# Two-layer backbone with HGRN and retention mixing, gated feed-forward, final norm

A Trainium2 kernel in Tile, and a series of changes to it. Each change is traced through the code, then its result is given.

Each of two layers runs `mixer`, `w_out` and `ffn` as Python generators over 640 tokens in five blocks of 128, and `run` interleaves them with side lanes between yields. Each weight product of `ws`, `as_` and `as2` is made of three float32r matmuls from a high and a low part, accumulated in `ps` tiles of 1024 fp32. `Stream` loads weight slices by DMA, splits them on ScalarE and VectorE, and hands them out by their place in the list that `slots` returns. `x_add` adds the gated result to the residual `x` and leaves a sum of squares per column block in `ssq`, which `rstd` later sums into the norm's scale. Data dependencies and slot reuse among tiles are tracked from the order of the code.

## The inputs

The reference program's inputs, by name, type and shape:

~~~text
x_prompt: float32 [1, 128, 1024]
x_sample: float32 [1, 512, 1024]
state_hgrn: float32 [1, 2, 2, 4, 128, 128]
state_ret: float32 [1, 2, 2, 4, 128, 128]
c: float32 [1, 1024]
c_ctx: float32 [1024]
ada_w: float32 [2, 1024, 6144]
ada_b: float32 [2, 6144]
norm_mix: float32 [2, 1024]
norm_ffn: float32 [2, 1024]
w_in: float32 [2, 1024, 4608]
hgrn_lb_logits: float32 [2, 2, 512]
hgrn_norm: float32 [2, 512]
ret_decay_logit: float32 [2, 2, 4]
ret_norm: float32 [2, 512]
w_out: float32 [2, 1024, 1024]
w_up: float32 [2, 1024, 5632]
w_down: float32 [2, 2816, 1024]
norm_final: float32 [1024]
~~~

## The kernel

This version passes the check below. Parts that the changes do not touch are left out, as marked.

~~~python
import math
from contextlib import ExitStack
import numpy as np
import concourse.bass as bass
import concourse.tile as tile
from concourse import mybir
from concourse._compat import with_exitstack
F32 = mybir.dt.float32
F32R = mybir.dt.float32r
I32 = mybir.dt.int32
AF = mybir.ActivationFunctionType
ALU = mybir.AluOpType
AX = mybir.AxisListType
P = 128
DM = 1024
KT = DM // P
NT = 5
TOK = NT * P
HALF = TOK // 2
DEPTH = 2
NH = 4
DIN = 9 * 512
DFF = 2816
NF = DFF // P
EPS = 1e-6
FLOOR = 1e-12
OFF = {n: i * 512 for i, n in enumerate(["qa", "zf", "zb", "ia", "ga", "qb", "kb", "vb", "gb"])}
RAW_BUFS = 3
W_BUFS = 4
B_BUFS = 13
CH = (11, 11)
LATE = "r2"
LIM = (1, 1)
ORDER = ["h0", "a0", "h1", "b0", "r0", "h2", "r1", "a1", "b1", "r2", "h3", "r3"]
LAG = (5.3, 4.0)
ACC0 = -25.0
ACC1 = -25.0
Q_TAB = 2.6
KD = 2
FAST = (0, 1, 3)
CUT = 256
OUT_ORDER = [(2, 0), (3, 0), (2, 1), (3, 1), (2, 2), (2, 3), (2, 4), (3, 2), (3, 3), (3, 4)]
Q_SCAN = 2.65
Q_ADA = (3.0, 2.0, 4.0)
ADP_BUFS = 2
def view(t, off, dims):
    return bass.AP(t.tensor, t.offset + off, [list(t.ap[0])] + [list(d) for d in dims])
class Stream:
    def __init__(self, net, slots):
        self.net, self.slots = net, slots
        self.loaded = self.split = self.used = 0
        self.raw, self.ready = {}, {}
    def load(self):
        src, kk, nn = self.slots[self.loaded]
        raw = self.net.rawp.tile([P, 1024], F32, tag="raw", name="raw")
        self.net.nc.sync.dma_start(out=raw[:, :kk * nn].rearrange("p (k n) -> p k n", k=kk), in_=src)
        self.raw[self.loaded] = (raw, kk, nn)
        self.loaded += 1
    def cut(self):
        net, nc = self.net, self.net.nc
        raw, kk, nn = self.raw.pop(self.split)
        n = kk * nn
        hi = net.whp.tile([P, 1024], F32R, tag="wh", name="wh")
        lo = net.wlp.tile([P, 1024], F32R, tag="wl", name="wl")
        nc.scalar.copy(hi[:, :n], raw[:, :n])
        nc.vector.tensor_tensor(lo[:, :n], raw[:, :n], hi[:, :n].bitcast(F32), op=ALU.subtract)
        self.ready[self.split] = (hi[:, :n].rearrange("p (k n) -> p k n", k=kk),
                                  lo[:, :n].rearrange("p (k n) -> p k n", k=kk))
        self.split += 1
    def pump(self):
        while True:
            if self.split < self.loaded and self.split < self.used + W_BUFS:
                self.cut()
            elif self.loaded < len(self.slots) and self.loaded < self.split + RAW_BUFS:
                self.load()
            else:
                return
    def get(self, i):
        assert i < self.split, (i, self.split)
        return self.ready.pop(i)
    def take(self, n):
        return [self.get(self.used + j) for j in range(n)]
    def done(self, n=1, pump=True):
        self.used += n
        if pump:
            self.pump()
class Net:
    def __init__(self, ctx, tc, a, o):
        self.tc, self.nc, self.a, self.o = tc, tc.nc, a, o
        pool = lambda n, b, **k: ctx.enter_context(tc.tile_pool(name=n, bufs=b, **k))
# ... lines 91 to 107 left out
    def B(self, name, dt=F32):
        return self.Bp.tile([P, 1280], dt, tag="B", name=name)
    def ON(self, name, dt=F32):
        return self.onp.tile([P, 1280], dt, tag="on", name=name)
    def ps(self, name):
        return self.psp.tile([P, 1024], F32, tag="ps", name=name)
    def sm(self, name, n):
        return self.smp.tile([P, n], F32, tag="sm%d" % n, name=name)
    def run(self, main, quanta):
        for cost in main:
            self.clock += cost
            while self.pend and self.pend[0][0] <= self.clock:
                self.flush1()
            for lane, q in quanta.items():
                self.acc[lane] = self.acc.get(lane, 0.0) + cost
                while self.acc[lane] >= q:
                    self.acc[lane] -= q
                    self.step(lane)
    def step(self, lane):
        lst = self.lane[lane]
        if lst:
            try:
                next(lst[0][1])
            except StopIteration:
                self.finished.add(lst.pop(0)[0])
    def finish(self, lane, *names):
        lst = self.lane[lane]
        while any(n not in self.finished for n in names):
            self.step(lane)
    def drain(self, lane):
        lst = self.lane[lane]
        while lst:
            self.step(lane)
    def setup(self):
        nc, a = self.nc, self.a
        C = self.const
        self.x = C.tile([P, NT, DM], F32, name="x")
        self.ident = C.tile([P, P], F32, name="ident")
        self.onesr = C.tile([P, P], F32R, name="onesr")
        self.mask = C.tile([P, 5, P], I32, name="mask")
        self.rope = C.tile([P, 2, 512], F32, name="rope")
        self.ncol = C.tile([P, 8], F32, name="ncol")
        self.Dm = C.tile([P, DEPTH, NH, P], F32, name="Dm")
        self.cols = C.tile([P, 64], F32, name="cols")
        self.adab = C.tile([P, 96], F32, name="adab")
        self.lbc = C.tile([P, 2, 8], F32, name="lbc")
        self.oml = C.tile([P, 2, 8], F32, name="oml")
        self.gt = C.tile([P, 5, 16], F32, name="gt")
        self.hp = C.tile([P, 16], F32, name="hp")
        self.ep = C.tile([P, 16], F32, name="ep")
        self.ssq = C.tile([P, NT, 4], F32, name="ssq")
        self.modc = C.tile([P, DEPTH, 2, 2, 2, 8], F32, name="modc")
# ... lines 160 to 177 left out
        self.lgx = C.tile([P, 16], F32, name="lgx")
# ... lines 179 to 182 left out
        self.sTt = C.tile([P, 16], F32, name="sTt")
# ... lines 184 to 188 left out
        self.sel = C.tile([P, 2], F32, name="sel")
        nc.vector.tensor_tensor(self.sel, self.ident[:, 0:2], self.ident[:, 2:4], op=ALU.add)
    def setup_cols(self):
        nc, R1 = self.nc, self.R1
        pt = self.ps("pt")
        nc.tensor.transpose(pt[:, :64], R1[:64, :P], self.ident[:64, :64])
        nc.tensor.transpose(pt[:, 128:224], R1[:96, P:2 * P], self.ident[:96, :96])
        nc.vector.tensor_copy(self.cols, pt[:, :64])
        nc.vector.tensor_copy(self.adab, pt[:, 128:224])
    def setup_lb(self):
        nc = self.nc
        V = nc.vector
        L0, L1 = self.cols[:, 48:56], self.cols[:, 56:64]
        m = self.sm("m", 8)
        V.tensor_tensor(m, L0, L1, op=ALU.max)
        d = self.sm("d", 16)
        V.tensor_tensor(d[:, :8], L0, m, op=ALU.subtract)
        V.tensor_tensor(d[:, 8:], L1, m, op=ALU.subtract)
        e = self.sm("e", 16)
        nc.gpsimd.tensor_tensor(e, self.ep, d, op=ALU.pow)
        return lambda: self.setup_lb2(e)
    def setup_lb2(self, e):
        V = self.nc.vector
# ... lines 212 to 222 left out
    def ret_tables(self):
        nc, a = self.nc, self.a
        V = nc.vector
        lgx, dtri = self.lgx, self.ON("dtri")
        nc.scalar.dma_start(out=dtri[:, :512], in_=a["dtri"])
        onef = self.adp.tile([P, 512], F32, tag="ad", name="onef")
# ... lines 229 to 242 left out
        lg = self.const.tile([P, 16], F32, name="lg")
        w = self.const.tile([P, 3, 16], F32, name="w")
        V.tensor_tensor(w[:, 0], z, z, op=ALU.mult)
        K = 9
# ... lines 247 to 270 left out
    def pin(self, ins):
        return self.tc.keep_in_program_order(ins)
    def load_x(self, t):
        a = self.a
        src = a["x_prompt"].rearrange("b t d -> (b t) d") if t == 0 else \
            a["x_sample"].rearrange("b (n p) d -> (b n) p d", p=P)[t - 1]
        self.nc.sync.dma_start(out=self.x[:, t], in_=src)
    def mod_fin(self, l, m):
        V = self.nc.vector
        base = 48 * l + 24 * m
        for c in range(2):
            G, S = self.modc[:, l, m, 0, c], self.modc[:, l, m, 1, c]
            V.tensor_tensor(S, S, self.adab[:, base:base + 8], op=ALU.add)
            V.tensor_tensor(G, G, self.adab[:, base + 8:base + 16], op=ALU.add)
            ng = self.cols[:, 16 * m + 8 * l:16 * m + 8 * l + 8]
            V.scalar_tensor_tensor(G, G, 1.0, ng, op0=ALU.add, op1=ALU.mult)
    def ada_first(self):
        nc, a = self.nc, self.a
        V = nc.vector
        raws, xn, rs, xt = [], {}, {}, {}
        def load(i):
            col = (1 - i % 2) * 1024 + (i // 2) * 512
            for j in range(4):
                w = self.B("adw")
                nc.sync.dma_start(out=w[:, :1024].rearrange("p (k n) -> p k n", k=2),
                                  in_=a["ada_w"][0, 2 * j * P:(2 * j + 2) * P, col:col + 512].rearrange(
                                      "(k p) n -> p k n", p=P))
                raws.append(w)
        pr, pc, row, cuts = {}, {}, {}, {}
        def cut(i, j):
            w = raws[4 * i + j]
            if i < 2 or j == 2:
                hi, lo = self.whp.tile([P, 1024], F32R, tag="wh", name="ahi"), \
                    self.wlp.tile([P, 1024], F32R, tag="wl", name="alo")
            else:
                hi, lo = self.ON("ahi", F32R)[:, :1024], self.ON("alo", F32R)[:, :1024]
            nc.scalar.copy(hi, w[:, :1024])
            V.tensor_tensor(lo, w[:, :1024], hi.bitcast(F32), op=ALU.subtract)
            cuts[i, j] = hi, lo
        def mm(i, j0, j1):
            if j0 == 0:
                pr[i] = self.ps("pr")
            for k in range(2 * j0, 2 * j1):
                sl = slice(k % 2 * 512, k % 2 * 512 + 512)
                if i in FAST:
                    for n, wv in enumerate(cuts[i, k // 2]):
                        nc.tensor.matmul(pr[i][:, :512], self.srv[:, k], wv[:, sl],
                                         start=k == 0 and n == 0, stop=k == KT - 1 and n == 1)
                else:
                    nc.tensor.matmul(pr[i][:2, :512], self.sT[:, :, k], raws[4 * i + k // 2][:, sl],
                                     start=k == 0, stop=k == KT - 1)
            if j1 == 4:
                nr = 4 if i in FAST else 2
                row[i] = self.adp.tile([P, 512], F32, tag="ad", name="row")
                nc.scalar.copy(row[i][:nr, :512], pr[i][:nr, :512])
        def rt(i):
            nr = 4 if i in FAST else 2
            pc[i] = self.ps("pc")
            for q in range(4):
                nc.tensor.matmul(pc[i][:, 2 * q:2 * q + 2], row[i][:nr, q * P:(q + 1) * P], self.sel[:nr],
                                 start=True, stop=True)
        def fin(i):
            k0 = i // 2 * 4
            dst = self.modc[:, 0, 0, i % 2, :, k0:k0 + 4]
            bias = self.adab[:, 8 * (1 - i % 2) + k0:8 * (1 - i % 2) + k0 + 4]
            V.tensor_tensor(dst, pc[i][:, :8].rearrange("p (k c) -> p c k", c=2),
                            bias.unsqueeze(1).to_broadcast([P, 2, 4]), op=ALU.add)
            if i % 2 == 0:
                V.scalar_tensor_tensor(dst, dst, 1.0, self.cols[:, k0:k0 + 4].unsqueeze(1).to_broadcast([P, 2, 4]),
                                       op0=ALU.add, op1=ALU.mult)
        def sq(t):
            xn[t] = self.ON("xn")
            self.sq(t, 0, DM, 0, xn[t])
            rs[t] = self.rstd(t, 1)
        def xs(t):
            V.tensor_scalar(xn[t][:, :DM], self.x[:, t], rs[t], None, op0=ALU.mult)
        def tr(t):
            xt[t] = self.norm_b(t, xn[t])
        def xc(t):
            pt, xt[t] = xt[t], self.B("xt")
            nc.scalar.copy(xt[t][:, :DM], pt)
        def views(t, hf):
            k0 = 4 * hf
            return (xt[t][:, :DM].rearrange("p (k n) -> p k n", k=KT)[:, k0:k0 + 4],
                    *(self.hT[:, d, k0:k0 + 4, t * P:(t + 1) * P] for d in range(2)))
        def full(t, hf, kd=KD):
            k0, c = 4 * hf, 0 if t == 0 else 1
            f, hi, lo = views(t, hf)
            G, S = (self.modc[:, 0, 0, w, c, k0:k0 + 4] for w in range(2))
            for k in range(4):
                if k >= kd:
                    nc.scalar.activation(f[:, k], f[:, k], AF.Identity, bias=S[:, k:k + 1], scale=G[:, k:k + 1])
                else:
                    V.tensor_scalar(f[:, k], f[:, k], G[:, k:k + 1], S[:, k:k + 1], op0=ALU.mult, op1=ALU.add)
        def split(t, hf):
            f, hi, lo = views(t, hf)
            nc.scalar.copy(hi, f)
            V.tensor_tensor(lo, f, hi.bitcast(F32), op=ALU.subtract)
# ... lines 369 to 443 left out
    def ada_chunk(self, l, col, alloc, sink):
        nc, a = self.nc, self.a
        acc = alloc("acc")
        for k in range(KT):
            w = self.adp.tile([P, 512], F32, tag="ad", name="adw")
# ... lines 449 to 462 left out
                def sink(acc):
                    yield
                    pc = self.ps("pc")
                    for j in range(8):
                        nc.tensor.transpose(pc[:, j * P:(j + 1) * P], acc[:, j * P:(j + 1) * P], self.ident)
                    nc.vector.tensor_reduce(self.modc[:, l, m, 1 - which, :, hf * 4:hf * 4 + 4],
                                            pc.rearrange("p (c k n) -> p c k n", c=2, k=4), axis=AX.X, op=ALU.add)
                    yield
                yield from self.ada_chunk(l, 3072 * m + which * 1024 + hf * 512, alloc, sink)
        self.mod_fin(l, m)
    def ada_gate(self, l, m, alloc, out):
        nc, a = self.nc, self.a
        col0 = 3072 * m + 2048
        for c in range(2):
            g = alloc("gate")
            src = a["ada_b"][l, col0:col0 + 1024]
            nc.sync.dma_start(out=g[:, :1024], in_=bass.AP(src.tensor, src.offset, [[0, P], [1, 1024]]))
            out.append(g)
        for hf in range(2):
            def sink(acc):
                for c in range(2):
# ... lines 484 to 488 left out
                    pg = self.ps("pg")
                    nc.tensor.matmul(pg[:, :512], self.onesr, hl[:, :512], start=True, stop=False)
                    nc.tensor.matmul(pg[:, :512], self.onesr, hl[:, 512:1024], start=False, stop=True)
                    gv = out[c][:, hf * 512:hf * 512 + 512]
                    nc.vector.tensor_tensor(gv, gv, pg[:, :512], op=ALU.add)
                    yield
            yield from self.ada_chunk(l, col0 + hf * 512, alloc, sink)
    def sq(self, t, c0, n, slot, junk):
        self.nc.scalar.activation(junk[:, :n], self.x[:, t, c0:c0 + n], AF.Square,
                                  accum_out=self.ssq[:, t, slot:slot + 1])
    def rstd(self, t, parts):
        nc = self.nc
        ss = self.ssq[:, t, 0:1]
        if parts > 1:
            tot = self.sm("tot", 1)
            nc.vector.tensor_reduce(tot, self.ssq[:, t, 0:parts], axis=AX.X, op=ALU.add)
            ss = tot
        ms = self.sm("ms", 1)
        nc.vector.tensor_scalar(ms, ss, 1.0 / DM, EPS, op0=ALU.mult, op1=ALU.add)
        rs = self.sm("rs", 1)
        nc.gpsimd.tensor_tensor(rs, ms, self.hp[:, :1], op=ALU.pow)
        return rs
    def norm_b(self, t, xn):
        pt = self.ps("pt")
        for k in range(KT):
            self.nc.tensor.transpose(pt[:, k * P:(k + 1) * P], xn[:, k * P:(k + 1) * P], self.ident)
        return pt
    def norm_c(self, t, src, l, m):
        nc = self.nc
        km = KT // 2
        c = 0 if t == 0 else 1
        full = self.ON("full")
        fv = full[:, :DM].rearrange("p (k n) -> p k n", k=KT)
        sv = src[:, :DM].rearrange("p (k n) -> p k n", k=KT)
        G, S = self.modc[:, l, m, 0, c], self.modc[:, l, m, 1, c]
        hi, lo = self.hT[:, 0, :, t * P:(t + 1) * P], self.hT[:, 1, :, t * P:(t + 1) * P]
        for k in range(km):
            nc.scalar.activation(fv[:, k], sv[:, k], AF.Identity, bias=S[:, k:k + 1], scale=G[:, k:k + 1])
        bc = lambda v: v[:, km:].unsqueeze(2).to_broadcast([P, KT - km, P])
        nc.vector.tensor_tensor(fv[:, km:], sv[:, km:], bc(G), op=ALU.mult)
        nc.vector.tensor_tensor(fv[:, km:], fv[:, km:], bc(S), op=ALU.add)
        for a, b in ((0, km), (km, KT)):
            nc.scalar.copy(hi[:, a:b], fv[:, a:b])
            nc.vector.tensor_tensor(lo[:, a:b], fv[:, a:b], hi[:, a:b].bitcast(F32), op=ALU.subtract)
    def new_hT(self):
        self.hT = self.hTp.tile([P, 2, KT, TOK], F32R, tag="hT", name="hT")
    def ws(self, *evacs, mid=None, order=None):
        n = len(evacs)
        slots = [None] * n
        pss = [None] * n
        cut = CUT if mid or order else HALF
        mm = self.nc.tensor.matmul
        base = self.W.used
        def part(u, hf, k0, k1):
            hi, lo = slots[u]
            sl = slice(cut, TOK) if hf else slice(0, cut)
            o = pss[u][:, 512 - cut + sl.start:512 - cut + sl.stop]
            for k in range(k0, k1):
                h_hi, h_lo = self.hT[:, 0, k, sl], self.hT[:, 1, k, sl]
                mm(o, hi[:, k], h_hi, start=k == 0, stop=False)
                mm(o, hi[:, k], h_lo, start=False, stop=False)
                mm(o, lo[:, k], h_hi, start=False, stop=k == KT - 1)
        if order is None:
            order = [(u, hf, 4 * q, 4 * q + 4) for hf in range(2) for u in range(n) for q in range(2)]
        for i, op in enumerate(order):
            if callable(op):
                op()
                continue
            u, hf, k0, k1 = op
            while mid and hf and self.pend:
                self.flush1()
            if pss[u] is None:
                pss[u] = self.ps("gw")
                slots[u] = self.W.get(base + u)
            part(u, hf, k0, k1)
            if mid and i == 1:
                self.W.pump()
            if hf == 1 and k1 == KT:
                self.W.done()
                evacs[u](pss[u][:, 512 - cut:512 - cut + TOK].rearrange("p (a b) -> p a b", a=2))
            yield 5.1e-3 * (TOK - cut if hf else cut)
    def as_(self, ksrc, nslots, groups, evac, pump=True):
        slots = self.W.take(nslots)
        ks = [(s, j) for s, (hi, lo) in enumerate(slots) for j in range(hi.shape[1])]
        mm = self.nc.tensor.matmul
        nk = len(ks)
        for g in groups:
            ps = self.ps("ga")
            for gi, t in enumerate(g):
                o = ps[:, 256 * gi:256 * gi + 256]
                for i, (s, j) in enumerate(ks):
                    hi, lo = slots[s]
                    a_hi, a_lo = ksrc(i, t)
                    mm(o, a_hi, hi[:, j], start=i == 0, stop=False)
                    mm(o, a_hi, lo[:, j], start=False, stop=False)
                    mm(o, a_lo, hi[:, j], start=False, stop=i == nk - 1)
                    if i % 4 == 3 and i != nk - 1:
                        yield 1.31
                if gi != len(g) - 1:
                    yield 1.31
            if g is groups[-1]:
                self.W.done(nslots, pump)
            evac(g, ps)
            yield 1.31
    def h_src(self, i, t):
        return self.hT[:, 0, i, t * P:(t + 1) * P], self.hT[:, 1, i, t * P:(t + 1) * P]
    def v_unit(self, name):
        v = self.B(name)
        v5 = v.rearrange("p (t n) -> p t n", t=NT)
        def evac(g, ps):
            n = len(g)
            self.nc.scalar.copy(v5[:, g[0]:g[0] + n], ps[:, :256 * n].rearrange("p (t n) -> p t n", t=n))
        yield from self.as_(self.h_src, 2, [[0, 1, 2, 3], [4]], evac)
        return v5
    def hgrn_gemm(self, l, h, first, mid, lim):
        nc = self.nc
        st = {}
        F = st["F"] = self.B("F").rearrange("p (d t) -> p d t", d=2)
        KK = st["KK"] = self.B("KK").rearrange("p (d t) -> p d t", d=2)
        def gate(di, fd, kd):
            lb = self.lbc[:, l, 4 * di + h:4 * di + h + 1]
            om = self.oml[:, l, 4 * di + h:4 * di + h + 1]
            def evac(ps):
                v3 = lambda x: x.rearrange("p (a b) -> p a b", a=2)
                nc.scalar.activation(v3(F[:, fd]), ps, AF.Sigmoid)
                nc.scalar.activation(v3(KK[:, kd]), ps, AF.Sigmoid, scale=-1.0)
                nc.scalar.activation(F[:, fd], F[:, fd], AF.Identity, bias=lb, scale=om)
                nc.scalar.mul(KK[:, kd], KK[:, kd], om)
            return evac
        if not first:
            yield from self.ws(gate(0, 1, 0))
            yield from self.ws(gate(1, 0, 1))
            while len(self.chains) > lim:
                self.step("scan")
        QS = st["QS"] = self.B("QS").rearrange("p (d t) -> p d t", d=2)
        def evq(ps):
            q = QS[:, 0].rearrange("p (a b) -> p a b", a=2)
            nc.scalar.activation(q, ps, AF.Sigmoid)
            nc.vector.tensor_tensor(q, q, ps, op=ALU.mult)
# ... lines 628 to 634 left out
    def hgrn_chain(self, l, h, st, vref, on):
        nc = self.nc
        V = nc.vector
        F, KK, QS = st["F"], st["KK"], st["QS"]
        V.tensor_scalar(F, F, FLOOR, None, op0=ALU.max)
        V.tensor_tensor(QS[:, 1], KK[:, 0], KK[:, 1], op=ALU.add)
        QQ = self.B("QQ").rearrange("p (d t) -> p d t", d=2)
        V.tensor_tensor(QQ, F, QS[:, 0:1].to_broadcast([P, 2, TOK]), op=ALU.mult)
        yield
        A = self.B("A")
        A5 = A[:, :TOK].rearrange("p (i t) -> p i t", i=NT)
        def lview(b):
            return [[2 * b, TOK // (2 * b)], [TOK + b, 2], [1, b]]
        def xcopy(b):
            X = self.B("X")
            xd = [[2 * b, TOK // (2 * b)], [b, 2], [1, b]]
            nc.scalar.copy(view(X, 0, xd), view(QQ, 0, lview(b)))
            nc.scalar.copy(view(X, TOK, xd), view(KK, 0, lview(b)))
            return X
# ... lines 654 to 657 left out
        X = xcopy(1)
        nc.scalar.copy(A[:, :TOK], pd[:, :TOK])
        yield
        for lev in range(7):
# ... lines 662 to 670 left out
            if lev < 6:
                X = xcopy(2 * b)
# ... lines 673 to 682 left out
        T128 = self.smp.tile([P, 2, NT], F32, tag="t128", name="T128")
        V.tensor_copy(T128, view(F, 0, [[TOK, 2], [P, NT]]))
        S = self.B("S")
# ... lines 686 to 711 left out
    def states(self, S, S8, pu, oname, l, h, dec):
        nc = self.nc
        for j in range(3):
            for d in range(2):
                i = (j + 1) if d == 0 else (4 - j)
                nc.vector.scalar_tensor_tensor(S8[:, d, j + 1], S8[:, d, j], dec(d, i),
                                               pu[:, (4 * d + j + 1) * P:(4 * d + j + 2) * P],
                                               op0=ALU.mult, op1=ALU.add)
        so = S[:, 1024:1280].rearrange("p (d n) -> p d n", d=2)
        nc.scalar.copy(so, pu.rearrange("p (d j n) -> p d j n", d=2, j=4)[:, :, 0])
        nc.scalar.dma_start(out=self.o[oname][0, l, :, h].rearrange("d k v -> k d v"), in_=so)
    def head_out(self, src, junk, on, hc):
        nc = self.nc
        ss = self.sm("hs", 16)
        for i in range(NT):
            nc.scalar.activation(junk[:, i * P:(i + 1) * P], src[:, i * P:(i + 1) * P], AF.Square,
                                 accum_out=ss[:, i:i + 1])
        nc.vector.tensor_scalar(ss[:, 5:10], ss[:, 0:5], 1.0 / P, EPS, op0=ALU.mult, op1=ALU.add)
        nc.gpsimd.tensor_tensor(ss[:, 10:15], ss[:, 5:10], self.hp[:, :5], op=ALU.pow)
        nc.vector.tensor_tensor(on[:, :, hc:hc + P], src.rearrange("p (i n) -> p i n", i=NT),
                                ss[:, 10:15].unsqueeze(2).to_broadcast([P, NT, P]), op=ALU.mult)
    def ret_gemm(self, l, h):
        nc = self.nc
        QR = self.B("QR").rearrange("p (d t) -> p d t", d=2)
        for d in range(2):
            def evac(ps, d=d):
                o = QR[:, d].rearrange("p (a b) -> p a b", a=2)
                if d == 0:
                    nc.scalar.copy(o, ps)
                else:
                    nc.scalar.mul(o, ps, float(np.float32(P ** -0.5)))
            yield from self.ws(evac)
        return QR
    def ret_chain(self, l, h, QR, vref, on):
        nc = self.nc
        V = nc.vector
        SW = self.B("SW")
# ... lines 749 to 760 left out
        A = self.B("Ar")
# ... lines 762 to 768 left out
        S = self.B("Sr")
# ... lines 770 to 789 left out
        O = self.B("O")
# ... lines 791 to 794 left out
        for i in range(1, NT):
            nc.tensor.matmul(pi[:, (i - 1) * P:i * P], QR[:, 0, i * P:(i + 1) * P], S8[:, 0, i - 1],
                             start=True, stop=True)
            nc.tensor.matmul(pi[:, (i + 3) * P:(i + 4) * P], QR[:, 0, i * P:(i + 1) * P], S8[:, 1, 4 - i],
                             start=True, stop=True)
        V.scalar_tensor_tensor(O[:, P:TOK], pi[:, :512], g(0, cf), O[:, P:TOK], op0=ALU.mult, op1=ALU.add)
        V.scalar_tensor_tensor(O[:, P:TOK], pi[:, 512:], g(1, cb), O[:, P:TOK], op0=ALU.mult, op1=ALU.add)
        yield
        mu = self.sm("mu", 8)
        V.tensor_reduce(mu[:, :5], o5, axis=AX.X, op=ALU.add)
        V.tensor_scalar(mu[:, :5], mu[:, :5], 1.0 / P, None, op0=ALU.mult)
        V.tensor_tensor(o5, o5, mu[:, :5].unsqueeze(2).to_broadcast([P, NT, P]), op=ALU.subtract)
        self.head_out(O[:, :TOK], A[:, TOK:], on, hc)
    def mixer(self, l, mid):
        self.on = []
        self.g_m = []
        vr, on = {}, {}
        for i, op in enumerate(ORDER):
            k, j = op[0], int(op[1])
            if k in "ab":
                vr.setdefault(op, [None])[0] = yield from self.v_unit("v" + k)
                continue
            lim = LIM[0 if k == "h" else 1]
            nm = "ab"[k == "r"] + str(j // 2)
            vr.setdefault(nm, [None])
            if nm not in on:
                on[nm] = self.ON("on").rearrange("p (t n) -> p t n", t=NT)
            if k == "h":
                st = yield from self.hgrn_gemm(l, j, i == 0, mid, lim)
                ch = self.hgrn_chain(l, j, st, vr[nm], on[nm])
            else:
                while len(self.chains) > lim:
                    self.step("scan")
                QR = yield from self.ret_gemm(l, j)
                if l == 0:
                    self.finish("tab", "tables")
                ch = self.ret_chain(l, j, QR, vr[nm], on[nm])
            self.chains.append(((l, k, j), ch))
            if op == LATE:
                self.lanes.append(((l, "gm"), self.ada_gate(l, 0, self.B, self.g_m)))
        self.on = [on[n] for n in ("a0", "a1", "b0", "b1")]
        self.oT = [None] * KT
        for u in range(4):
            self.finish("scan", (l, "hr"[u // 2], 2 * (u % 2)), (l, "hr"[u // 2], 2 * (u % 2) + 1))
            yield from self.g_unit(l, u)
    def g_unit(self, l, u):
        nc = self.nc
        on = self.on[u]
        ot = []
        def tpose(ts):
            if not ot:
                ot.extend(self.B("oT", F32R).rearrange("p (d t) -> p d t", d=2) for _ in range(2))
                self.oT[2 * u:2 * u + 2] = ot
            pt = self.ps("pto")
            n = len(ts)
            for c in range(2):
                for j, t in enumerate(ts):
                    nc.tensor.transpose(pt[:, (c * n + j) * P:(c * n + j + 1) * P], on[:, t, c * P:(c + 1) * P],
                                        self.ident)
            for c in range(2):
                kt = 2 * u + c
                i = 32 + 4 * l + kt if kt < 4 else 40 + 4 * l + kt - 4
                gn = self.cols[:, i:i + 1]
                sl = slice(ts[0] * P, (ts[-1] + 1) * P)
                src = pt[:, c * n * P:(c + 1) * n * P]
                nc.scalar.mul(ot[c][:, 0, sl], src, gn)
                nc.vector.scalar_tensor_tensor(ot[c][:, 1, sl], src, gn, ot[c][:, 0, sl].bitcast(F32),
                                               op0=ALU.mult, op1=ALU.subtract)
        def evac(g, ps):
            n = len(g)
            sg = self.adp.tile([P, 512], F32, tag="ad", name="sg")
            nc.scalar.activation(sg[:, :256 * n], ps[:, :256 * n], AF.Silu)
            o = on[:, g[0]:g[0] + n]
            nc.vector.tensor_tensor(o, o, sg[:, :256 * n].rearrange("p (t n) -> p t n", t=n), op=ALU.mult)
            self.flushT()
            self.pendT.append(lambda: tpose(g))
        yield from self.as_(self.h_src, 2, [[0, 1], [2, 3], [4]], evac)
    def flushT(self):
        while self.pendT:
            self.pendT.pop(0)()
    def x_add(self, gates, n0, t, ps, slot):
        nc = self.nc
        g = gates[0 if t == 0 else 1][:, n0:n0 + 256]
        tmp = self.adp.tile([P, 512], F32, tag="ad", name="xa")
        nc.vector.tensor_tensor(tmp[:, :256], ps, g, op=ALU.mult)
        xs = self.x[:, t, n0:n0 + 256]
        nc.vector.tensor_tensor(xs, xs, tmp[:, :256], op=ALU.add)
        if slot is not None:
            self.sq(t, n0, 256, slot, tmp[:, 256:])
    def w_out(self, l):
        self.finish("ada", (l, "gm"))
        def src(i, t):
            return self.oT[i][:, 0, t * P:(t + 1) * P], self.oT[i][:, 1, t * P:(t + 1) * P]
        for n in range(2):
            def evac(g, ps):
                t, = g
                self.flushT()
                self.x_add(self.g_m, 256 * n, t, ps[:, :256], n)
            yield from self.as_(src, 2, [[t] for t in range(NT)], evac)
        if l == 0:
            self.finish("ada", (0, "cf"))
        self.new_hT()
        def evac2(n, t, ps):
            self.x_add(self.g_m, 256 * n, t, ps[:, :256], n)
            if n == 3:
                self.add_norm(t, l, 1)
        yield from self.as2(src, OUT_ORDER, evac2)
    def as2(self, ksrc, order, evac):
        slots = self.W.take(4)
        mm = self.nc.tensor.matmul
        for n, t in order:
            ps = self.ps("ga")
            o = ps[:, :256]
            for i in range(KT):
                hi, lo = slots[2 * (n - 2) + i // 4]
                j = i % 4
                a_hi, a_lo = ksrc(i, t)
                mm(o, a_hi, hi[:, j], start=i == 0, stop=False)
                mm(o, a_hi, lo[:, j], start=False, stop=False)
                mm(o, a_lo, hi[:, j], start=False, stop=i == KT - 1)
                if i == 3:
                    yield 1.31
            if t == NT - 1:
                self.W.done(2, n == 2)
            evac(n, t, ps)
            yield 1.31
    def add_norm(self, t, l, m):
        xn = self.ON("xn")
        nc, rs = self.nc, self.rstd(t, 4)
        nc.vector.tensor_scalar(xn[:, :DM], self.x[:, t], rs, None, op0=ALU.mult)
        self.pend.append((self.clock + LAG[m], t, xn, l, m))
    def flush1(self):
        _, t, xn, l, m = self.pend.pop(0)
        self.norm_c(t, self.norm_b(t, xn), l, m)
    def ffn(self, l, mid):
        nc = self.nc
        self.g_f = []
        self.lanes.append(((l, "gf"), self.ada_gate(l, 1, self.ON, self.g_f)))
        if l + 1 < DEPTH:
            for m in range(2):
                self.lanes.append(((l + 1, "c", m), self.ada_cols(l + 1, m, self.ON)))
        for ci, nch in enumerate(CH):
            last = ci == len(CH) - 1
            act = []
            def pair():
                st = {}
                def eg(ps):
                    st["sg"] = self.B("sgf")
                    nc.scalar.activation(st["sg"][:, :TOK].rearrange("p (a b) -> p a b", a=2), ps, AF.Silu)
                def eu(ps):
                    sg = st["sg"]
                    at = self.B("act", F32R).rearrange("p (d t) -> p d t", d=2)
                    fv = sg[:, TOK:]
                    nc.vector.tensor_tensor(fv.rearrange("p (a b) -> p a b", a=2),
                                            sg[:, :TOK].rearrange("p (a b) -> p a b", a=2), ps, op=ALU.mult)
                    nc.scalar.copy(at[:, 0], fv)
                    nc.vector.tensor_tensor(at[:, 1], fv, at[:, 0].bitcast(F32), op=ALU.subtract)
                    act.append(at)
                return eg, eu
            evs = [e for f in range(nch) for e in pair()]
            if ci == 0:
                yield from self.ws(*evs[:3], mid=mid)
                evs = evs[3:]
            for e in evs:
                yield from self.ws(e)
            def src(i, t):
                return act[i][:, 0, t * P:(t + 1) * P], act[i][:, 1, t * P:(t + 1) * P]
            if ci == 0:
                self.finish("ada", (l, "gf"))
            for n in range(4):
                fin = last and n == 3
                if fin and l + 1 < DEPTH:
                    self.drain("ada")
                    self.new_hT()
                def evac(g, ps):
                    t, = g
                    self.x_add(self.g_f, 256 * n, t, ps[:, :256], n if last else None)
                    if fin:
                        if l + 1 < DEPTH:
                            self.add_norm(t, l + 1, 0)
                        else:
                            self.final(t)
                yield from self.as_(src, -(-nch // 4), [[t] for t in range(NT)], evac,
                                    not (fin and l + 1 < DEPTH))
    def final(self, t):
        nc = self.nc
        if t == 0:
            self.nf = self.ON("nf")
            src = self.a["norm_final"]
            nc.sync.dma_start(out=self.nf[:, :DM], in_=bass.AP(src.tensor, 0, [[0, P], [1, DM]]))
        y = self.B("y")
        rs = self.rstd(t, 4)
        dst = self.a_out(t)
        step = DM if t < NT - 1 else DM // 2
        for c in range(0, DM, step):
            sl = slice(c, c + step)
            nc.vector.scalar_tensor_tensor(y[:, sl], self.x[:, t, sl], rs, self.nf[:, sl], op0=ALU.mult, op1=ALU.mult)
            nc.sync.dma_start(out=dst[:, sl], in_=y[:, sl])
    def a_out(self, t):
        if t == 0:
            return self.o["o_prompt"].rearrange("b t d -> (b t) d")
        return self.o["o_sample"].rearrange("b (n p) d -> (b n) p d", p=P)[t - 1]
    def slots(self):
        a = self.a
        out = []
        def ws(w, c):
            out.append((w[:, c:c + P].rearrange("(k p) n -> p k n", p=P), KT, P))
        def as_(w, r0, nk, c):
            for k in range(0, nk, 4):
                kk = min(4, nk - k)
                r = r0 + k * P
                out.append((w[r:r + kk * P, c:c + 256].rearrange("(k p) n -> p k n", p=P), kk, 256))
        for l in range(DEPTH):
            wi, wo, wu, wd = a["w_in"][l], a["w_out"][l], a["w_up"][l], a["w_down"][l]
            for op in ORDER:
                k, j = op[0], int(op[1])
                if k in "ab":
                    as_(wi, 0, KT, OFF["ia" if k == "a" else "vb"] + 256 * j)
                for nm in {"h": ("zf", "zb", "qa"), "r": ("qb", "kb")}.get(k, ()):
                    ws(wi, OFF[nm] + P * j)
            for u in range(4):
                as_(wi, 0, KT, OFF["gb" if u // 2 else "ga"] + 256 * (u % 2))
            for n in range(4):
                as_(wo, 0, KT, 256 * n)
            f0 = 0
            for nch in CH:
                for f in range(f0, f0 + nch):
                    ws(wu, f * P)
                    ws(wu, DFF + f * P)
                for n in range(4):
                    as_(wd, f0 * P, nch, 256 * n)
                f0 += nch
        return out
    def build(self):
        nc = self.nc
        self.W = Stream(self, self.slots())
        self.boot = ExitStack()
        self.boot.enter_context(self.tc.manual_schedule())
        self.setup()
        self.boot_order = self.ada_first()
        self.lane["tab"].append(("tables", self.ret_tables()))
        self.lanes.append(((0, "cf"), self.ada_cols(0, 1, self.ON)))
        self.acc["ada"] = ACC0
        self.acc["tab"] = ACC1
        mid = False
        for l in range(DEPTH):
            self.run(self.mixer(l, mid), {"scan": Q_SCAN, "ada": Q_ADA[0], "tab": Q_TAB})
            self.run(self.w_out(l), {"ada": Q_ADA[1]})
            self.run(self.ffn(l, True), {"ada": Q_ADA[2]})
            mid = True
@with_exitstack
def tile_backbone(ctx: ExitStack, tc: tile.TileContext, a, o):
    Net(ctx, tc, a, o).build()
_INS = ["x_prompt", "x_sample", "state_hgrn", "state_ret", "c", "c_ctx", "ada_w", "ada_b", "norm_mix", "norm_ffn",
        "w_in", "hgrn_lb_logits", "hgrn_norm", "ret_decay_logit", "ret_norm", "w_out", "w_up", "w_down", "norm_final"]
_OUTS = [("o_prompt", (1, 128, 1024)), ("o_sample", (1, 512, 1024)),
         ("o_hgrn", (1, 2, 2, 4, 128, 128)), ("o_ret", (1, 2, 2, 4, 128, 128))]
def _consts():
# ... lines 1053 to 1055 left out
    for lev in range(5):
        b = 1 << lev
        same = (i[:, None] // (2 * b)) == (i[None, :] // (2 * b))
        opp = ((i[:, None] // b) % 2) != ((i[None, :] // b) % 2)
        mask[:, lev] = same & opp
    quarter = 32
# ... lines 1062 to 1064 left out
    for q in range(4):
        pos = (t // 64 if q < 2 else t % 64).astype(f)
        ang = (pos[None, :] * inv[:, None]).astype(f)
        rope[32 * q:32 * q + 32, 0] = np.cos(ang)
        rope[32 * q:32 * q + 32, 1] = np.sin(ang) * f(-1.0 if q % 2 == 0 else 1.0)
    d = (i[None, :] - i[:, None]).astype(f)
    dtri = np.stack([np.maximum(d, 0), np.maximum(-d, 0), (d >= 0).astype(f), (d <= 0).astype(f)], 1)
    ncol = np.zeros((P, 8), f)
    for n, v in enumerate((i + 1, P - i, P - 1 - i, i, np.full(P, P))):
        ncol[:, n] = v
    return {"ident": np.eye(P, dtype=f), "mask": mask.reshape(P, -1), "rope": rope.reshape(P, -1),
            "dtri": np.ascontiguousarray(dtri.reshape(P, -1)), "ncol": ncol}
def kernel(**inputs):
    import concourse.bacc as _bacc
    from concourse.bass_utils import run_bass_kernel_spmd as _run
    nc = _bacc.Bacc("TRN2", target_bir_lowering=False, num_devices=1)
    arrays = {n: np.ascontiguousarray(inputs[n]) for n in _INS}
    arrays.update(_consts())
    a = {n: nc.dram_tensor("in_" + n, v.shape, mybir.dt.from_np(v.dtype), kind="ExternalInput").ap()
         for n, v in arrays.items()}
    o = {n: nc.dram_tensor(n, s, F32, kind="ExternalOutput").ap() for n, s in _OUTS}
    with tile.TileContext(nc) as tc:
        tile_backbone(tc, a, o)
    r = _run(nc, [{"in_" + n: v for n, v in arrays.items()}], core_ids=[0])
    return tuple(r.results[0][n] for n, _ in _OUTS)
~~~

## The check

Each version is built for the chip and then run in the instruction-level simulator with its race detector on. The run must end, and the outputs must be finite and agree with the reference within bounds. A version can fail by a data race (a PSUM bank conflict among them), a semaphore race, a deadlock, NaN or inf, wrong values, a read of memory that it has not written, or a refusal by the build. The simulator fills memory that was never written with NaN and refuses most reads of bytes that still belong to an earlier tile. Tile gives a tile its slot at its first write; tiles of one tag take their slots in the order in which the code first writes them, while other ready work may be reordered; a deadlock over slots is found when the kernel is built.

## Change 1, to the kernel above

~~~diff
--- before.py
+++ after.py
@@ -983,7 +983,7 @@
             src = self.a["norm_final"]
             nc.sync.dma_start(out=self.nf[:, :DM], in_=bass.AP(src.tensor, 0, [[0, P], [1, DM]]))
         y = self.B("y")
-        rs = self.rstd(t, 4)
+        rs = self.rstd(t, 2)
         dst = self.a_out(t)
         step = DM if t < NT - 1 else DM // 2
         for c in range(0, DM, step):
~~~

The change makes `final` compute its scale with `self.rstd(t, 2)` in place of `self.rstd(t, 4)`. Two things are to be checked: whether the `ssq` slots that this call sums together cover all DM columns of `self.x[:, t]`, and whether each of those slots holds the value that the last `ffn` wrote before `rstd` reads it.

In the second chunk of `ffn`, `last` is true, and the evac calls `self.x_add(self.g_f, 256 * n, t, ps[:, :256], n if last else None)` for n = 0 to 3. `x_add` ends in `self.sq(t, n0, 256, slot, tmp[:, 256:])`, so slot n holds the squares of columns 256n to 256n + 255. With `parts` at 2, `rstd` reduces `self.ssq[:, t, 0:2]`, which is columns 0 to 511, and then multiplies by `1.0 / DM` with DM = 1024. Half of the columns are missing while the divisor counts all of them.

The passes run n = 0, 1, 2, 3, and `final(t)` follows `x_add` of n = 3 in the same evac. Each `accum_out` and the reduce name the same `ssq` tile, so the tracked read waits for the writes. Slots 0 and 1 are current; the number of slots is what is wrong.

The mean square comes out near half, so `rs` is about √2 too large for every row of `o_prompt` and `o_sample`. `add_norm` still sums four parts, so both layers, and the states in `o_hgrn` and `o_ret`, are untouched.

Verdict: it gives wrong values.

Result: the version gave wrong values.

~~~text
output 0 (1, 128, 1024): relative error 4.635e-01 (under 2e-2 is asked for); farthest at (0, 80, 582): -11.66482162475586 for -7.9325032234191895
output 1 (1, 512, 1024): relative error 4.443e-01 (under 2e-2 is asked for); farthest at (0, 433, 847): 12.552151679992676 for 8.37130355834961
output 2 (1, 2, 2, 4, 128, 128): relative error 1.795e-06 (under 2e-2 is asked for); farthest at (0, 0, 0, 2, 124, 55): 3.051311492919922 for 3.0512983798980713
output 3 (1, 2, 2, 4, 128, 128): relative error 2.632e-06 (under 2e-2 is asked for); farthest at (0, 1, 1, 2, 58, 3): 3.4770944118499756 for 3.477116584777832
~~~

## Change 2, to the kernel above

~~~diff
--- before.py
+++ after.py
@@ -548,6 +548,25 @@
                 mm(o, hi[:, k], h_hi, start=k == 0, stop=False)
                 mm(o, hi[:, k], h_lo, start=False, stop=False)
                 mm(o, lo[:, k], h_hi, start=False, stop=k == KT - 1)
+        def both(u, k0, k1):
+            hi, lo = slots[u]
+            sls = [slice(0, cut), slice(cut, TOK)]
+            os_ = [pss[u][:, 512 - cut + s.start:512 - cut + s.stop] for s in sls]
+            for k in range(k0, k1):
+                for i, (w, d) in enumerate(((hi, 0), (hi, 1), (lo, 0))):
+                    for o, sl in zip(os_, sls):
+                        mm(o, w[:, k], self.hT[:, d, k, sl], start=k == 0 and i == 0, stop=k == KT - 1 and i == 2)
+        if order is None and not mid:
+            for u in range(n):
+                pss[u] = self.ps("gw")
+                slots[u] = self.W.get(base + u)
+                for q in range(4):
+                    both(u, 2 * q, 2 * q + 2)
+                    if q == 3:
+                        self.W.done()
+                        evacs[u](pss[u][:, 512 - cut:512 - cut + TOK].rearrange("p (a b) -> p a b", a=2))
+                    yield 5.1e-3 * TOK / 2
+            return
         if order is None:
             order = [(u, hf, 4 * q, 4 * q + 4) for hf in range(2) for u in range(n) for q in range(2)]
         for i, op in enumerate(order):
@@ -874,13 +893,14 @@
             self.pendT.pop(0)()
     def x_add(self, gates, n0, t, ps, slot):
         nc = self.nc
-        g = gates[0 if t == 0 else 1][:, n0:n0 + 256]
+        n = ps.shape[1]
+        g = gates[0 if t == 0 else 1][:, n0:n0 + n]
         tmp = self.adp.tile([P, 512], F32, tag="ad", name="xa")
-        nc.vector.tensor_tensor(tmp[:, :256], ps, g, op=ALU.mult)
-        xs = self.x[:, t, n0:n0 + 256]
-        nc.vector.tensor_tensor(xs, xs, tmp[:, :256], op=ALU.add)
+        nc.vector.tensor_tensor(tmp[:, :n], ps, g, op=ALU.mult)
+        xs = self.x[:, t, n0:n0 + n]
+        nc.vector.tensor_tensor(xs, xs, tmp[:, :n], op=ALU.add)
         if slot is not None:
-            self.sq(t, n0, 256, slot, tmp[:, 256:])
+            self.sq(t, n0, n, slot, tmp)
     def w_out(self, l):
         self.finish("ada", (l, "gm"))
         def src(i, t):
~~~

The change gives `ws` a path, `both`, that runs both token halves per weight slice when `order` and `mid` are unset, and sizes `x_add` from `ps`. Two things are to be checked: whether the two accumulation groups that `both` keeps open lie in separate PSUM banks, and whether the `Square` output into `tmp` lands only after the add has read `tmp`.

With `order` and `mid` unset, `cut` is HALF, 320. `os_` therefore slices columns 192 to 511 and 512 to 831 of a tile of 1024 fp32. A bank holds 512 fp32, so each half lies in its own bank. The Trainium skill's page on PSUM states that a starting matmul clears the written bits of the one bank that it writes. Each half has one start, at `k == 0 and i == 0`, and the 23 matmuls that follow it accumulate without being cleared by the other half. The three products are those of `part`, and `evacs[u]` reads columns 192 to 831 after the last stop. `W.done()` raises `used` by one per unit, so `self.W.get(base + u)` names the slot at `used`.

Every caller passes `ps[:, :256]`, so `n` is 256. The add reads `tmp[:, :n]` and writes `xs`. `sq` reads those same columns of `self.x`, so the activation waits for that add to finish, and by then `tmp` has been read. Overwriting `tmp` with squares harms nothing, since only `accum_out` is used later.

Verdict: it passes the check.

Result: the version passed the check.

## Change 3, on top of change 2

~~~diff
--- before.py
+++ after.py
@@ -905,17 +905,14 @@
         self.finish("ada", (l, "gm"))
         def src(i, t):
             return self.oT[i][:, 0, t * P:(t + 1) * P], self.oT[i][:, 1, t * P:(t + 1) * P]
-        for n in range(2):
-            def evac(g, ps):
-                t, = g
-                self.flushT()
-                self.x_add(self.g_m, 256 * n, t, ps[:, :256], n)
-            yield from self.as_(src, 2, [[t] for t in range(NT)], evac)
+        def evac(t, ps):
+            self.x_add(self.g_m, 0, t, ps, 0)
+        yield from self.cols_512(src, KT, evac, self.flushT)
         if l == 0:
             self.finish("ada", (0, "cf"))
         self.new_hT()
         def evac2(n, t, ps):
-            self.x_add(self.g_m, 256 * n, t, ps[:, :256], n)
+            self.x_add(self.g_m, 256 * n, t, ps[:, :256], n - 1)
             if n == 3:
                 self.add_norm(t, l, 1)
         yield from self.as2(src, OUT_ORDER, evac2)
@@ -938,9 +935,39 @@
                 self.W.done(2, n == 2)
             evac(n, t, ps)
             yield 1.31
+    def cols_512(self, ksrc, nk, evac, early=None):
+        mm = self.nc.tensor.matmul
+        sizes = [nk % 2] * (nk % 2) + [2] * (nk // 2)
+        pss = [None] * 3
+        def part(t, k0, slot):
+            hi, lo = slot
+            if pss[t // 2] is None:
+                pss[t // 2] = self.ps("ga")
+            o = pss[t // 2][:, t % 2 * 512:t % 2 * 512 + 512]
+            for j in range(hi.shape[1]):
+                i = k0 + j
+                a_hi, a_lo = ksrc(i, t)
+                mm(o, a_hi, hi[:, j], start=i == 0, stop=False)
+                mm(o, a_hi, lo[:, j], start=False, stop=False)
+                mm(o, a_lo, hi[:, j], start=False, stop=i == nk - 1)
+            return o, 0.63 * hi.shape[1]
+        k = 0
+        for kk in sizes:
+            slot, = self.W.take(1)
+            for t in range(NT):
+                o, cost = part(t, k, slot)
+                if t == NT - 1:
+                    self.W.done()
+                if k + kk == nk:
+                    evac(t, o)
+                if early and t == 1:
+                    early()
+                    early = None
+                yield cost
+            k += kk
     def add_norm(self, t, l, m):
         xn = self.ON("xn")
-        nc, rs = self.nc, self.rstd(t, 4)
+        nc, rs = self.nc, self.rstd(t, 3)
         nc.vector.tensor_scalar(xn[:, :DM], self.x[:, t], rs, None, op0=ALU.mult)
         self.pend.append((self.clock + LAG[m], t, xn, l, m))
     def flush1(self):
@@ -981,14 +1008,20 @@
                 return act[i][:, 0, t * P:(t + 1) * P], act[i][:, 1, t * P:(t + 1) * P]
             if ci == 0:
                 self.finish("ada", (l, "gf"))
-            for n in range(4):
-                fin = last and n == 3
+            def add(t, ps, n0, slot):
+                self.x_add(self.g_f, n0, t, ps, slot if last else None)
+            yield from self.cols_512(src, nch, lambda t, ps: add(t, ps, 0, 0))
+            if not last:
+                yield from self.cols_512(src, nch, lambda t, ps: add(t, ps, 512, None))
+                continue
+            for n in (2, 3):
+                fin = n == 3
                 if fin and l + 1 < DEPTH:
                     self.drain("ada")
                     self.new_hT()
                 def evac(g, ps):
                     t, = g
-                    self.x_add(self.g_f, 256 * n, t, ps[:, :256], n if last else None)
+                    add(t, ps[:, :256], 256 * n, n - 1)
                     if fin:
                         if l + 1 < DEPTH:
                             self.add_norm(t, l + 1, 0)
@@ -1003,7 +1036,7 @@
             src = self.a["norm_final"]
             nc.sync.dma_start(out=self.nf[:, :DM], in_=bass.AP(src.tensor, 0, [[0, P], [1, DM]]))
         y = self.B("y")
-        rs = self.rstd(t, 4)
+        rs = self.rstd(t, 3)
         dst = self.a_out(t)
         step = DM if t < NT - 1 else DM // 2
         for c in range(0, DM, step):
@@ -1024,6 +1057,13 @@
                 kk = min(4, nk - k)
                 r = r0 + k * P
                 out.append((w[r:r + kk * P, c:c + 256].rearrange("(k p) n -> p k n", p=P), kk, 256))
+        def c512(w, r0, nk, c):
+            k = 0
+            while k < nk:
+                kk = 2 - (nk - k) % 2
+                r = r0 + k * P
+                out.append((w[r:r + kk * P, c:c + 512].rearrange("(k p) n -> p k n", p=P), kk, 512))
+                k += kk
         for l in range(DEPTH):
             wi, wo, wu, wd = a["w_in"][l], a["w_out"][l], a["w_up"][l], a["w_down"][l]
             for op in ORDER:
@@ -1034,15 +1074,20 @@
                     ws(wi, OFF[nm] + P * j)
             for u in range(4):
                 as_(wi, 0, KT, OFF["gb" if u // 2 else "ga"] + 256 * (u % 2))
-            for n in range(4):
+            c512(wo, 0, KT, 0)
+            for n in (2, 3):
                 as_(wo, 0, KT, 256 * n)
             f0 = 0
             for nch in CH:
                 for f in range(f0, f0 + nch):
                     ws(wu, f * P)
                     ws(wu, DFF + f * P)
-                for n in range(4):
-                    as_(wd, f0 * P, nch, 256 * n)
+                c512(wd, f0 * P, nch, 0)
+                if f0 + nch < NF:
+                    c512(wd, f0 * P, nch, 512)
+                else:
+                    for n in (2, 3):
+                        as_(wd, f0 * P, nch, 256 * n)
                 f0 += nch
         return out
     def build(self):
~~~

The change computes some `w_out` and `ffn` output columns 512 at a time through `cols_512`, with matching `c512` weight slots and three `ssq` parts. Two things are to be checked: whether the `ps` tiles held across all weight slots leave a buffer for `flushT` and the lanes, and whether `ssq` slots 0 to 2 cover each column once before every `rstd`.

`cols_512` opens three `ps` tiles, for t = 0 and 1, 2 and 3, and 4. Each is 1024 fp32, two banks, so they hold six of the eight banks that the Trainium skill's PSUM page gives. Each t owns 512 columns, one whole bank, so its one start at `i == 0` clears no other group. `early` runs at t == 1 of the first slot, when only `pss[0]` is open; the single pending `tpose`, for block 4, takes one tile and precedes the first `part` on block 4. The printed sinks fill and read `pc` or `pg` before their next yield, so the lane keeps one tile open, and two banks, room for a fourth tile, remain for it; the pool's `bufs` is among the lines left out.

`c512` and `sizes` agree: four slots of 2 for 8, one of 1 and five of 2 for 11. In `w_out`, slot 0 takes columns 0 to 511 because `ps.shape[1]` is 512, and `n - 1` sends the next two blocks of 256 to slots 1 and 2. The last `ffn` chunk writes the same three, its first passes None, and `add_norm` and `final` sum three after n == 3.

Verdict: it passes the check.

Result: the version passed the check.

## Change 4, on top of change 3

~~~diff
--- before.py
+++ after.py
@@ -32,6 +32,7 @@
 LATE = "r2"
 LIM = (1, 1)
 ORDER = ["h0", "a0", "h1", "b0", "r0", "h2", "r1", "a1", "b1", "r2", "h3", "r3"]
+OUT_ORDER = [(2, 0), (3, 0), (2, 1), (3, 1), (2, 2), (2, 3), (2, 4), (3, 2), (3, 3), (3, 4)]
 LAG = (5.3, 4.0)
 ACC0 = -25.0
 ACC1 = -25.0
@@ -39,7 +40,6 @@
 KD = 2
 FAST = (0, 1, 3)
 CUT = 256
-OUT_ORDER = [(2, 0), (3, 0), (2, 1), (3, 1), (2, 2), (2, 3), (2, 4), (3, 2), (3, 3), (3, 4)]
 Q_SCAN = 2.65
 Q_ADA = (3.0, 2.0, 4.0)
 ADP_BUFS = 2
@@ -1021,7 +1021,7 @@
                     self.new_hT()
                 def evac(g, ps):
                     t, = g
-                    add(t, ps[:, :256], 256 * n, n - 1)
+                    self.x_add(self.g_f, 256 * n, t, ps[:, :256], n if last else None)
                     if fin:
                         if l + 1 < DEPTH:
                             self.add_norm(t, l + 1, 0)
@@ -1036,7 +1036,7 @@
             src = self.a["norm_final"]
             nc.sync.dma_start(out=self.nf[:, :DM], in_=bass.AP(src.tensor, 0, [[0, P], [1, DM]]))
         y = self.B("y")
-        rs = self.rstd(t, 3)
+        rs = self.rstd(t, 4)
         dst = self.a_out(t)
         step = DM if t < NT - 1 else DM // 2
         for c in range(0, DM, step):
~~~

The change moves `OUT_ORDER`, has the last `ffn` columns write `ssq` slot `n` in place of `n - 1`, and makes `final` sum four parts. Two things are to be checked: whether all four slots that `final` sums were written from the finished `x`, and whether the three that `add_norm` sums cover each column once after both `w_out` and `ffn`.

In the last chunk of `ffn`, `cols_512` passes slot 0 for columns 0 to 511. The loop `for n in (2, 3)` now gives `x_add` the slot `n`, so columns 512 to 767 go to slot 2 and 768 to 1023 to slot 3. Nothing in this chunk writes slot 1. Its last writer is `evac2` in `w_out`, whose `n - 1` stored the squares of columns 512 to 767 before `ffn` added to them. `final` sums slots 0 to 3 and so counts that block twice, once with old values.

`add_norm` calls `rstd(t, 3)`. After `w_out`, slots 0 to 2 hold columns 0 to 511, 512 to 767 and 768 to 1023, which is complete. After `ffn` of layer 0 they hold 0 to 511, the old 512 to 767 and the new 512 to 767. Columns 768 to 1023 sit in slot 3, unread.

That call comes first. Layer 1's mixer receives a wrongly scaled input, so its states in `o_hgrn` and `o_ret` are wrong, while layer 0's are already made. `final` adds its own error to both token outputs. `OUT_ORDER` keeps its value.

Verdict: it gives wrong values.

Result: the version gave wrong values.

~~~text
output 0 (1, 128, 1024): relative error 9.357e-02 (under 2e-2 is asked for); farthest at (0, 63, 550): 2.4214391708374023 for 3.2552378177642822
output 1 (1, 512, 1024): relative error 8.819e-02 (under 2e-2 is asked for); farthest at (0, 112, 496): 7.65015172958374 for 8.488787651062012
output 2 (1, 2, 2, 4, 128, 128): relative error 9.161e-02 (under 2e-2 is asked for); farthest at (0, 1, 1, 1, 28, 99): -3.289391279220581 for -2.765842914581299
output 3 (1, 2, 2, 4, 128, 128): relative error 1.791e-01 (under 2e-2 is asked for); farthest at (0, 1, 0, 3, 121, 77): 6.570153713226318 for 4.823387145996094
~~~

## Change 5, to the kernel above

~~~diff
--- before.py
+++ after.py
@@ -895,7 +895,7 @@
             self.finish("ada", (0, "cf"))
         self.new_hT()
         def evac2(n, t, ps):
-            self.x_add(self.g_m, 256 * n, t, ps[:, :256], n)
+            self.x_add(self.g_m, 256 * n, t, ps[:, :256], n - 1)
             if n == 3:
                 self.add_norm(t, l, 1)
         yield from self.as2(src, OUT_ORDER, evac2)
@@ -918,9 +918,39 @@
                 self.W.done(2, n == 2)
             evac(n, t, ps)
             yield 1.31
+    def cols_512(self, ksrc, nk, evac, early=None):
+        mm = self.nc.tensor.matmul
+        sizes = [nk % 2] * (nk % 2) + [2] * (nk // 2)
+        pss = [None] * 3
+        def part(t, k0, slot):
+            hi, lo = slot
+            if pss[t // 2] is None:
+                pss[t // 2] = self.ps("ga")
+            o = pss[t // 2][:, t % 2 * 512:t % 2 * 512 + 512]
+            for j in range(hi.shape[1]):
+                i = k0 + j
+                a_hi, a_lo = ksrc(i, t)
+                mm(o, a_hi, hi[:, j], start=i == 0, stop=False)
+                mm(o, a_hi, lo[:, j], start=False, stop=False)
+                mm(o, a_lo, hi[:, j], start=False, stop=i == nk - 1)
+            return o, 0.63 * hi.shape[1]
+        k = 0
+        for kk in sizes:
+            slot, = self.W.take(1)
+            for t in range(NT):
+                o, cost = part(t, k, slot)
+                if t == NT - 1:
+                    self.W.done()
+                if k + kk == nk:
+                    evac(t, o)
+                if early and t == 1:
+                    early()
+                    early = None
+                yield cost
+            k += kk
     def add_norm(self, t, l, m):
         xn = self.ON("xn")
-        nc, rs = self.nc, self.rstd(t, 4)
+        nc, rs = self.nc, self.rstd(t, 3)
         nc.vector.tensor_scalar(xn[:, :DM], self.x[:, t], rs, None, op0=ALU.mult)
         self.pend.append((self.clock + LAG[m], t, xn, l, m))
     def flush1(self):
@@ -1004,6 +1034,13 @@
                 kk = min(4, nk - k)
                 r = r0 + k * P
                 out.append((w[r:r + kk * P, c:c + 256].rearrange("(k p) n -> p k n", p=P), kk, 256))
+        def c512(w, r0, nk, c):
+            k = 0
+            while k < nk:
+                kk = 2 - (nk - k) % 2
+                r = r0 + k * P
+                out.append((w[r:r + kk * P, c:c + 512].rearrange("(k p) n -> p k n", p=P), kk, 512))
+                k += kk
         for l in range(DEPTH):
             wi, wo, wu, wd = a["w_in"][l], a["w_out"][l], a["w_up"][l], a["w_down"][l]
             for op in ORDER:
~~~

The change makes `evac2` write `ssq` slot `n - 1`, makes `add_norm` sum three parts, and adds `cols_512` and `c512` without calling them. Two things are to be checked: whether the four column blocks of `w_out` reach `add_norm` through slots 0 to 2 with none lost, and whether the slots that `ffn` writes match what `add_norm` sums for the next layer.

The first loop of `w_out` still runs n = 0 and 1 and passes slot `n`: columns 0 to 255 go to slot 0 and 256 to 511 to slot 1. `evac2` now passes `n - 1`, so n = 2 puts columns 512 to 767 into slot 1 and n = 3 puts 768 to 1023 into slot 2. Slot 1 has two writers for the same t. The kernel reuses slots from layer to layer as fresh sums, so the second write replaces the first. `rstd(t, 3)` in `add_norm` then sums 768 of the 1024 columns; 256 to 511 are lost.

The last chunk of `ffn` still passes `n if last else None`, so it fills slots 0 to 3 with 256 columns each. For layer 1 `add_norm` sums slots 0 to 2 and leaves out columns 768 to 1023. `final` still sums four, which matches `ffn`.

The fault in `w_out` of layer 0 is met first: its `ffn` gets an input scaled too high. Both faults reach layer 1, so its states and both token outputs come out wrong. `cols_512` and `c512` are never called and change no slot.

Verdict: it gives wrong values.

Result: the version gave wrong values.

~~~text
output 0 (1, 128, 1024): relative error 1.445e-01 (under 2e-2 is asked for); farthest at (0, 28, 873): 0.6209694147109985 for 2.0162458419799805
output 1 (1, 512, 1024): relative error 1.513e-01 (under 2e-2 is asked for); farthest at (0, 147, 345): -1.2090262174606323 for 0.49562087655067444
output 2 (1, 2, 2, 4, 128, 128): relative error 1.297e-01 (under 2e-2 is asked for); farthest at (0, 1, 1, 1, 9, 47): -3.1601309776306152 for -2.4193081855773926
output 3 (1, 2, 2, 4, 128, 128): relative error 2.539e-01 (under 2e-2 is asked for); farthest at (0, 1, 0, 3, 121, 77): 6.99281120300293 for 4.823387145996094
~~~

## Change 6, to the kernel above

This one passes the check and is taken as given; later changes start from it.

~~~diff
--- before.py
+++ after.py
@@ -1004,6 +1004,13 @@
                 kk = min(4, nk - k)
                 r = r0 + k * P
                 out.append((w[r:r + kk * P, c:c + 256].rearrange("(k p) n -> p k n", p=P), kk, 256))
+        def c512(w, r0, nk, c):
+            k = 0
+            while k < nk:
+                kk = 2 - (nk - k) % 2
+                r = r0 + k * P
+                out.append((w[r:r + kk * P, c:c + 512].rearrange("(k p) n -> p k n", p=P), kk, 512))
+                k += kk
         for l in range(DEPTH):
             wi, wo, wu, wd = a["w_in"][l], a["w_out"][l], a["w_up"][l], a["w_down"][l]
             for op in ORDER:
~~~

## Change 7, on top of change 6

~~~diff
--- before.py
+++ after.py
@@ -39,7 +39,6 @@
 KD = 2
 FAST = (0, 1, 3)
 CUT = 256
-OUT_ORDER = [(2, 0), (3, 0), (2, 1), (3, 1), (2, 2), (2, 3), (2, 4), (3, 2), (3, 3), (3, 4)]
 Q_SCAN = 2.65
 Q_ADA = (3.0, 2.0, 4.0)
 ADP_BUFS = 2
@@ -874,53 +873,72 @@
             self.pendT.pop(0)()
     def x_add(self, gates, n0, t, ps, slot):
         nc = self.nc
-        g = gates[0 if t == 0 else 1][:, n0:n0 + 256]
+        g = gates[0 if t == 0 else 1][:, n0:n0 + 512]
         tmp = self.adp.tile([P, 512], F32, tag="ad", name="xa")
-        nc.vector.tensor_tensor(tmp[:, :256], ps, g, op=ALU.mult)
-        xs = self.x[:, t, n0:n0 + 256]
-        nc.vector.tensor_tensor(xs, xs, tmp[:, :256], op=ALU.add)
+        nc.vector.tensor_tensor(tmp, ps, g, op=ALU.mult)
+        xs = self.x[:, t, n0:n0 + 512]
+        nc.vector.tensor_tensor(xs, xs, tmp, op=ALU.add)
         if slot is not None:
-            self.sq(t, n0, 256, slot, tmp[:, 256:])
+            self.sq(t, n0, 512, slot, tmp)
     def w_out(self, l):
         self.finish("ada", (l, "gm"))
         def src(i, t):
             return self.oT[i][:, 0, t * P:(t + 1) * P], self.oT[i][:, 1, t * P:(t + 1) * P]
-        for n in range(2):
-            def evac(g, ps):
-                t, = g
-                self.flushT()
-                self.x_add(self.g_m, 256 * n, t, ps[:, :256], n)
-            yield from self.as_(src, 2, [[t] for t in range(NT)], evac)
+        def evac(t, ps):
+            self.flushT()
+            self.x_add(self.g_m, 0, t, ps, 0)
+        yield from self.cols_512(src, KT, 0, evac)
         if l == 0:
             self.finish("ada", (0, "cf"))
         self.new_hT()
-        def evac2(n, t, ps):
-            self.x_add(self.g_m, 256 * n, t, ps[:, :256], n)
-            if n == 3:
-                self.add_norm(t, l, 1)
-        yield from self.as2(src, OUT_ORDER, evac2)
-    def as2(self, ksrc, order, evac):
-        slots = self.W.take(4)
+        def evac2(t, ps):
+            self.x_add(self.g_m, 512, t, ps, 1)
+            self.add_norm(t, l, 1)
+        yield from self.cols_512(src, KT, 4, evac2)
+    def cols_512(self, ksrc, nk, held, evac):
         mm = self.nc.tensor.matmul
-        for n, t in order:
-            ps = self.ps("ga")
-            o = ps[:, :256]
-            for i in range(KT):
-                hi, lo = slots[2 * (n - 2) + i // 4]
-                j = i % 4
+        sizes = [nk % 2] * (nk % 2) + [2] * (nk // 2)
+        pss = [None] * 3
+        def part(t, k0, slot):
+            hi, lo = slot
+            if pss[t // 2] is None:
+                pss[t // 2] = self.ps("ga")
+            o = pss[t // 2][:, t % 2 * 512:t % 2 * 512 + 512]
+            for j in range(hi.shape[1]):
+                i = k0 + j
                 a_hi, a_lo = ksrc(i, t)
                 mm(o, a_hi, hi[:, j], start=i == 0, stop=False)
                 mm(o, a_hi, lo[:, j], start=False, stop=False)
-                mm(o, a_lo, hi[:, j], start=False, stop=i == KT - 1)
-                if i == 3:
-                    yield 1.31
-            if t == NT - 1:
-                self.W.done(2, n == 2)
-            evac(n, t, ps)
-            yield 1.31
+                mm(o, a_lo, hi[:, j], start=False, stop=i == nk - 1)
+            return o, 0.68 * hi.shape[1]
+        k = 0
+        for kk in sizes[:len(sizes) - held]:
+            slot, = self.W.take(1)
+            outs = []
+            for t in range(NT):
+                o, cost = part(t, k, slot)
+                outs.append(o)
+                if t == NT - 1:
+                    self.W.done()
+                    k += kk
+                if k == nk:
+                    for u in range(NT):
+                        evac(u, outs[u])
+                yield cost
+        if not held:
+            return
+        slots = self.W.take(held)
+        for t in range(NT):
+            for i, slot in enumerate(slots):
+                o, cost = part(t, k + 2 * i, slot)
+                if t == NT - 1:
+                    self.W.done()
+                if i == held - 1:
+                    evac(t, o)
+                yield cost
     def add_norm(self, t, l, m):
         xn = self.ON("xn")
-        nc, rs = self.nc, self.rstd(t, 4)
+        nc, rs = self.nc, self.rstd(t, 2)
         nc.vector.tensor_scalar(xn[:, :DM], self.x[:, t], rs, None, op0=ALU.mult)
         self.pend.append((self.clock + LAG[m], t, xn, l, m))
     def flush1(self):
@@ -961,21 +979,19 @@
                 return act[i][:, 0, t * P:(t + 1) * P], act[i][:, 1, t * P:(t + 1) * P]
             if ci == 0:
                 self.finish("ada", (l, "gf"))
-            for n in range(4):
-                fin = last and n == 3
+            for n in range(2):
+                fin = last and n == 1
                 if fin and l + 1 < DEPTH:
                     self.drain("ada")
                     self.new_hT()
-                def evac(g, ps):
-                    t, = g
-                    self.x_add(self.g_f, 256 * n, t, ps[:, :256], n if last else None)
+                def evac(t, ps):
+                    self.x_add(self.g_f, 512 * n, t, ps, n if last else None)
                     if fin:
                         if l + 1 < DEPTH:
                             self.add_norm(t, l + 1, 0)
                         else:
                             self.final(t)
-                yield from self.as_(src, -(-nch // 4), [[t] for t in range(NT)], evac,
-                                    not (fin and l + 1 < DEPTH))
+                yield from self.cols_512(src, nch, 4 if fin else 0, evac)
     def final(self, t):
         nc = self.nc
         if t == 0:
@@ -983,7 +999,7 @@
             src = self.a["norm_final"]
             nc.sync.dma_start(out=self.nf[:, :DM], in_=bass.AP(src.tensor, 0, [[0, P], [1, DM]]))
         y = self.B("y")
-        rs = self.rstd(t, 4)
+        rs = self.rstd(t, 2)
         dst = self.a_out(t)
         step = DM if t < NT - 1 else DM // 2
         for c in range(0, DM, step):
@@ -1021,15 +1037,15 @@
                     ws(wi, OFF[nm] + P * j)
             for u in range(4):
                 as_(wi, 0, KT, OFF["gb" if u // 2 else "ga"] + 256 * (u % 2))
-            for n in range(4):
-                as_(wo, 0, KT, 256 * n)
+            for n in range(2):
+                c512(wo, 0, KT, 512 * n)
             f0 = 0
             for nch in CH:
                 for f in range(f0, f0 + nch):
                     ws(wu, f * P)
                     ws(wu, DFF + f * P)
-                for n in range(4):
-                    as_(wd, f0 * P, nch, 256 * n)
+                for n in range(2):
+                    c512(wd, f0 * P, nch, 512 * n)
                 f0 += nch
         return out
     def build(self):
~~~

The change replaces `as2` and the 256-column passes of `w_out` and `ffn` with `cols_512`, which works 512 columns at a time and can hold weight slots. Two things are to be checked: whether `flushT` issues the last pending `tpose` before `part` reads those columns of `oT`, and whether the `ps` tiles held in `pss` leave buffers for the other tiles that need them.

The evac of `g_unit` calls `self.flushT()` and then appends `tpose(g)`, so each unit ends with the `tpose` of group `[4]` pending. The next unit issues it, but unit 3 has no successor: when `w_out` starts, the write of columns 512 to 639 of `oT[6]` and `oT[7]` is still in `pendT`. Within `w_out`, `flushT` now stands only in the first evac. With `held` at 0, `cols_512` calls that evac when `k == nk`, and `k` becomes 8 only at t == 4 of the fourth pass, after `part(4, 6, slot)`. That part calls `ksrc(6, 4)` and `ksrc(7, 4)`.

The matmul thus reads columns of `oT` that no earlier line wrote, and no dependency can hold it back. `oT` comes from the 13 slots of tag "B", so those bytes still belong to an earlier tile. On a chip the sums of block 4 would take in its leftovers.

The three tiles in `pss` hold six of eight PSUM banks, and the `pto` taken inside the evac needs two. Two are left, so this does not decide; a deadlock over slots would have stopped the build, before any read.

Verdict: it reads memory that it has not written, or goes out of bounds.

Result: the version read memory that it had not written, or went out of bounds.

~~~text
RuntimeError: Attempt to read data for sbuf tensor oT_4159 (id: 406) accessed memory that's potentially conflicting with
  - hl_3888 (line 108, id: 391)
~~~
